# A change to a kernel

A Trainium2 kernel in Tile. Each change is traced through the code before it is run; then its result is given, and at the end why.

## The inputs

From the reference program:

~~~python
D_MODEL = 1024
BATCH = 1
SEQ = 1024
DEPTH = 1
CHUNK = 64
Q_BLOCK = 128
MLA_WIDTH = D_MODEL // 2
MLA_V_DIM = 64
MLA_HEADS = MLA_WIDTH // MLA_V_DIM
MLA_QK_NOPE = 64
MLA_QK_ROPE = 32
MLA_Q_RANK = D_MODEL // 4
MLA_KV_RANK = D_MODEL // 8
ROPE_THETA = 10000.0
GDN_WIDTH = D_MODEL // 4
GDN_HEAD_DIM = 64
GDN_HEADS = GDN_WIDTH // GDN_HEAD_DIM
GDN_CONV = 4
POOL_WIDTH = D_MODEL - MLA_WIDTH - GDN_WIDTH
POOL_WINDOWS = (2, 4, 8, 16)
POOL_GROUPS = 4
POOL_GROUP_DIM = POOL_WIDTH // POOL_GROUPS
MIX_WIDTH = MLA_WIDTH + GDN_WIDTH + POOL_WIDTH
IN_SIZES = (MLA_Q_RANK, MLA_KV_RANK, MLA_QK_ROPE, GDN_WIDTH, GDN_WIDTH, GDN_WIDTH, GDN_WIDTH, GDN_HEADS, GDN_HEADS, POOL_WIDTH)
IN_PROJ_DIM = sum(IN_SIZES)
N_GROUPS = 4
EXPERTS_PER_GROUP = 8
N_EXPERTS = N_GROUPS * EXPERTS_PER_GROUP
TOP_K = 2
EXPERT_FF = D_MODEL // 4
MOE_BLOCK = 128
DEEPNORM_ALPHA = (2 * DEPTH) ** 0.25
DEEPNORM_BETA = (8 * DEPTH) ** -0.25
LN_EPS = 1e-5
RMS_EPS = 1e-6
F32 = jnp.float32
def setup_inputs(seed=0):
    out = dict(first_inputs(seed))
    for name, value in second_inputs(seed + 1).items():
        if name != "x":
            out[name + "_2"] = value
    return out
def setup_inputs(seed=0):
    import zlib
    import numpy as np
    out = dict(_drawn_inputs(seed))
    spreads = {}
    factors = {'mla_q_norm': 8.0,
     'mla_kv_norm': 6.065,
     'gdn_out_norm': 3.46,
     'pool_scale': 3.654,
     'router_b_group': 8.0,
     'router_b_expert': 8.0,
     'ffn1_norm_2': 2.93,
     'mix_norm_2': 4.642,
     'na_rpb_2': 8.0,
     'ssm_lam_re_2': 64.0,
     'ssm_lam_im_2': 18.203,
     'ssm_log_dt_2': 18.929,
     'ssm_b_re_2': 35.968,
     'ssm_b_im_2': 37.375,
     'ssm_c_re_2': 35.597,
     'ssm_c_im_2': 35.936,
     'ssm_glu_b_2': 64.0,
     'ffn2_norm_2': 3.345,
     'ple_norm_2': 51.744}
    for name, (base, spread) in spreads.items():
        noise = np.random.default_rng([zlib.crc32(name.encode()), seed]).standard_normal(out[name].shape)
        drawn = base * np.exp(spread * noise) if base else spread * noise
        out[name] = __import__('jax').numpy.asarray(drawn.astype(out[name].dtype))
    for name, factor in factors.items():
        out[name] = (out[name] * factor).astype(out[name].dtype)
    return out
~~~

## The kernel

This version passes the check below. Parts that the changes do not touch are left out, as marked.

~~~python
import itertools
import math
from contextlib import ExitStack
import numpy as np
import concourse.bass as bass
import concourse.tile as tile
from concourse import mybir
from concourse._compat import with_exitstack
import concourse._compat as _compat
def _quiet(msg, *args, **kwargs):
    pass
_compat.warn_once_per_call_stack = _quiet
_compat.log.warn_once_per_call_stack = _quiet
F32 = mybir.dt.float32
F32R = mybir.dt.float32r
BF16 = mybir.dt.bfloat16
I32 = mybir.dt.int32
AF = mybir.ActivationFunctionType
ALU = mybir.AluOpType
AX = mybir.AxisListType
PSUM = bass.MemoryType.PSUM
DRAM = bass.MemoryType.DRAM
D = 1024
T = 1024
NH = 512
HEADS = 8
NEG = -1.0e30
ALPHA = 2.0 ** 0.25
CAP = 104
LN_EPS = 1e-5
RMS_EPS = 1e-6
# ... lines 32 to 34 left out
    same = (p[:, None] // 64) == (p[None, :] // 64)
# ... lines 36 to 86 left out
VEC = {}
def _vec(name, width):
    VEC[name] = (sum(w for _, w in VEC.values()), width)
# ... lines 90 to 93 left out
NVEC = sum(w for _, w in VEC.values())
# ... lines 95 to 99 left out
    def put(name, a):
        s, w = VEC[name]
        v[:, s:s + w] = a
# ... lines 103 to 197 left out
def kernel_body(ctx: ExitStack, tc: tile.TileContext, I, C, out, taps=None, stop=99):
    nc = tc.nc
    taps = taps or {}
    sb = ctx.enter_context(tc.tile_pool(name="sb", bufs=1))
    pp = ctx.enter_context(tc.tile_pool(name="pp", bufs=1, space=PSUM))
    dr = ctx.enter_context(tc.tile_pool(name="dr", bufs=1, space=DRAM))
    def unit(tag, bufs):
        return lambda name="u", dt=F32: sb.tile([128, NH], dt, name=name, tag=tag, bufs=bufs)
    tA, tB, tC, tD, tE, tW = (unit(n, k) for n, k in (("A", 26), ("B", 16), ("C", 8), ("D", 10), ("E", 8), ("W", 12)))
    def raw(name="raw", cols=1024):
        return sb.tile([128, cols], F32, name=name, tag="raw", bufs=3)
    def tmp(name="tmp"):
        return sb.tile([128, NH], F32, name=name, tag="tmp", bufs=4)
    def tmpG(name="tmpG"):
        return sb.tile([128, NH], F32, name=name, tag="tmpG", bufs=2)
    def sub(name, cols=1024):
        return sb.tile([128, cols], F32, name=name, tag="sub", bufs=2)
    def bank(tag, bufs):
        return lambda name="b": pp.tile([128, NH], F32, name=name, tag=tag, bufs=bufs)
    bkA, bkP, bkB = bank("bA", 3), bank("bP", 3), bank("bB", 2)
    def small(cols, name, dt=F32, bufs=2):
        return sb.tile([128, cols], dt, name=name, tag=f"s_{name}", bufs=bufs)
    def const(cols, name, dt=F32):
        return sb.tile([128, cols], dt, name=name)
    def late(cols, name):
        return sb.tile([128, cols], F32, name=name, tag="late", bufs=2)
    def tap(name, dst, src):
        if name in taps:
            nc.sync.dma_start(dst(taps[name]), src)
# ... lines 227 to 229 left out
    ident, strict, lowerT, before, run64, tot0, tot1, ropesel = (s[:, i * 128:(i + 1) * 128] for s in (sq, sq1) for i in range(4))
    ones = const(128, "ones")
    nc.vector.memset(ones, 1.0)
    def vec(name, j, w=1):
        s = VEC[name][0]
        return vecs[:, s + j:s + j + w]
    half = lambda h: slice(h * NH, (h + 1) * NH)
    def hilo(hi, lo, src):
        nc.scalar.copy(hi, src)
        return nc.vector.tensor_sub(lo, src, hi.bitcast(F32)).ins
    def parts(hi, lo):
        return lambda a, n: (hi[:, a:a + n], lo[:, a:a + n])
    def mm3(ps, wh, wl, xh, xl, s, e, pin=False):
        i = nc.tensor.matmul(ps, wh, xh, start=s, stop=False)
        if pin:
            tc.keep_in_program_order(i)
        nc.tensor.matmul(ps, wh, xl, start=False, stop=False)
        nc.tensor.matmul(ps, wl, xh, start=False, stop=e)
    class W2:
        def __init__(self, src, cols, alloc=None, eng=None, stage=None, pin=False, scale=None, later=False):
            r = (stage or raw)("raw")
            i = (eng or nc.sync).dma_start(r[:, :cols], src)
            if pin:
                tc.keep_in_program_order(i)
            self.parts, self.todo = [], (r, cols, alloc, scale)
            if not later:
                self.split()
        def split(self):
            r, cols, alloc, scale = self.todo
            for s in range(0, cols, NH):
                n = min(NH, cols - s)
                hi, lo = (alloc or tW)("wh", F32R), (alloc or tW)("wl", F32R)
                if scale:
                    nc.gpsimd.tensor_mul(r[:, s:s + n], r[:, s:s + n], scale[s // NH])
                hilo(hi[:, :n], lo[:, :n], r[:, s:s + n])
                self.parts.append((hi, lo))
        def __call__(self, a, n):
            hi, lo = self.parts[a // NH]
            a %= NH
            return hi[:, a:a + n], lo[:, a:a + n]
    def rstd_rows(ps_ms, n, dim, eps):
        x = small(n, f"rx{n}", bufs=2)
        nc.vector.tensor_scalar(x, ps_ms, 1.0 / dim, eps, op0=ALU.mult, op1=ALU.add)
        return inverse_root(x, n)
    def inverse_root(x, n, s=None, r=None):
        s = small(n, f"rs{n}", bufs=2) if s is None else s
        nc.scalar.activation(s, x, AF.Sqrt)
        r = small(n, f"rr{n}", bufs=2) if r is None else r
        nc.vector.reciprocal(r, s)
        nc.vector.tensor_mul(s, r, r)
        nc.vector.tensor_mul(s, s, x)
        nc.vector.tensor_scalar(s, s, -0.5, 1.5, op0=ALU.mult, op1=ALU.add)
        nc.vector.tensor_mul(r, r, s)
        return r
    def sum_squares(srcs, bank, eng=nc.vector):
        acc = tmp("acc")
        for i, s in enumerate(srcs):
            if i == 0:
                nc.scalar.activation(acc, s, AF.Square)
            else:
                t = tmp("sqt")
                nc.scalar.activation(t, s, AF.Square)
                eng.tensor_add(acc, acc, t)
        for j in range(4):
            nc.tensor.matmul(bank[:, j:j + 1], acc[:, j * 128:(j + 1) * 128], ones[:, 0:1], start=True, stop=True)
    def bcast_rows(cols, bank):
        for j in range(4):
            nc.tensor.matmul(bank[:, j * 128:(j + 1) * 128], cols[:, j:j + 1].to_broadcast([128, 128]), ident,
                             start=True, stop=True)
# ... lines 299 to 325 left out
    def load(k):
        xk, wr_ = (tB("xk"), tB("xk")), tB("wk")
        for h in range(2):
            queue(xk[h], I["xT"][k * 128:(k + 1) * 128, half(h)])
        queue(wr_[:, 0:384], I["w_in_k"][k])
        return xk, wr_
# ... lines 332 to 340 left out
        wh, wl = tW("wkh", F32R), tW("wkl", F32R)
# ... lines 342 to 355 left out
    def proj_fm(j, h, w):
        b = bkA()
        for k in range(8):
            mm3(b, *w(k * 128, 128), *hT[k, h], k == 0, k == 7)
        return b
    def w_in_tile(j):
        return W2(I["w_in_fm"][j].rearrange("p k f -> p (k f)"), 1024)
    for i, s in enumerate((sq, sq1)):
        nc.scalar.dma_start(s, C["sq"][:, 4 * i:4 * i + 4].rearrange("p a b -> p (a b)"))
    modrows = dr.tile([4, 1024], F32, name="modrows")
# ... lines 366 to 383 left out
        def finish():
            b = bkB()
            nc.tensor.matmul(b[0:1, :], ones[:, 0:1], acc, start=True, stop=True)
            nc.vector.scalar_tensor_tensor(bm[0:1, :], b[0:1, :], 0.0 if i == 1 else 1.0, bm[0:1, :], op0=ALU.add, op1=ALU.add)
            nc.sync.dma_start(modrows[i:i + 1, half(h)], bm[0:1, :])
        return finish
    def mod_run():
        for i in range(4):
            for h in range(2):
                f = mod_rows(i, h)
                yield
                f()
        yield
# ... lines 397 to 453 left out
    def gate_sums():
        b = bkB()
        for i, m in enumerate((run64, tot0, tot1)):
            nc.tensor.matmul(b[:, i * 32:(i + 1) * 32], m, gg, start=True, stop=True)
        nc.vector.tensor_copy(gc, b[:, 0:32])
        nc.scalar.activation(egc, gc, AF.Exp)
        for r, i in ((slice(0, 64), 1), (slice(64, 128), 2)):
            nc.vector.tensor_sub(kds[r], b[r, i * 32:(i + 1) * 32], gc[r])
        nc.scalar.activation(kds, kds, AF.Exp)
        nc.scalar.activation(egl0, b[:, 32:64], AF.Exp)
        nc.scalar.activation(egl1, b[:, 64:96], AF.Exp)
        nc.vector.tensor_mul(bge, beta, egc)
# ... lines 466 to 489 left out
    d_blk = dr.tile([3, 128, 1024], F32, name="d_blk")
    d_qk = dr.tile([8, 128, NH], F32, name="d_qk")
    d_kq = dr.tile([8, 128, NH], F32, name="d_kq")
    Am, kb = {}, {}
    def chunk_matrices(t):
        al = tB if t < 4 else tA
# ... lines 496 to 511 left out
        E, X = al("E"), al("X")
# ... lines 513 to 555 left out
    def step():
        for f in itertools.islice(side, 1):
            f()
    yT = dr.tile([D, T], F32, name="yT")
    def store_yT(row, h, ps, scale=None, alloc=tmp):
        y = alloc("yo")
        if scale is None:
            nc.scalar.copy(y, ps)
        else:
            nc.scalar.mul(y, ps, scale)
        nc.sync.dma_start(yT[row * 128:(row + 1) * 128, half(h)], y)
        tap("yT", lambda a: a[row * 128:(row + 1) * 128, half(h)], y)
# ... lines 568 to 602 left out
    def pool_mix(j):
        for h in range(2):
            b = bkA()
            nc.tensor.matmul(b, mixes[j][0], mixes[j][1][:, half(h)], start=True, stop=True)
            store_yT(6 + j, h, b, vec("pool_scale", j))
# ... lines 608 to 667 left out
        t_ = tmp("cn")
# ... lines 669 to 680 left out
        hi, lo = ckn[t // 4]
        s = slice((t % 4) * 128, (t % 4 + 1) * 128)
        wh, wl = wv(0, 512)
# ... lines 684 to 693 left out
        t_ = tmpG("fs")
# ... lines 695 to 733 left out
    S, S_ = {}, late(512, "S")
# ... lines 735 to 777 left out
    def state_norm():
        for i in range(4):
            s_ = tmpG("sq")
            nc.scalar.activation(s_, oo[i], AF.Square)
            nc.vector.tensor_reduce(so[:, i * 8:(i + 1) * 8], h8(s_), axis=AX.X, op=ALU.add)
        ro = rstd_rows(so, 32, 64.0, RMS_EPS)
        for i in range(4):
            nc.vector.tensor_mul(h8(oo[i]), h8(oo[i]), ro[:, i * 8:(i + 1) * 8, None].to_broadcast([128, 8, 64]))
            (nc.gpsimd, nc.vector)[i % 2].tensor_mul(oo[i], oo[i], zs[i])
    def state_out():
        for h in range(2):
            for j in range(2):
                b = bkB()
                for t in range(4):
                    nc.tensor.transpose(b[:, t * 128:(t + 1) * 128],
                                        oo[2 * h + t // 2][:, (t % 2) * 256 + j * 128:(t % 2) * 256 + (j + 1) * 128], ident)
                hi, lo = tA("yh", F32R), tA("yl", F32R)
                hilo(hi, lo, b)
                yt[4 + j, h] = parts(hi, lo)
                if "yT" in taps:
                    store_yT(4 + j, h, b, alloc=tmpG)
    def brow(src, i, alloc, eng=None):
        a = [alloc("row") for _ in range(2)]
        for h in range(2):
            (eng or nc.scalar).dma_start(a[h], src[i:i + 1, half(h)].to_broadcast([128, NH]))
        return a
    xr1 = [dr.tile([T, NH], F32, name=f"xr1{n}") for n in range(2)]
    gt1, w_half = [], {}
    def wo_load(n):
        if n == 0:
            gt1.extend(brow(modrows, 0, tA))
            for k in (6, 7):
                for h in range(2):
                    yt[k, h] = W2(yT[k * 128:(k + 1) * 128, half(h)], NH, tA, stage=sub)
        w_half[n] = [W2(I["w_out"][k * 128:(k + 1) * 128, half(n)], NH, tB, stage=sub, scale=gt1[n:]) for k in range(4, 8)]
    def wo_first(n, t):
        x_ = tmpG("x_")
        nc.sync.dma_start(x_, I["x"][t * 128:(t + 1) * 128, half(n)])
        b = bkB()
        for k in range(4):
            mm3(b, *yt[4 + k, t // 4]((t % 4) * 128, 128), *w_half[n][k](0, NH), k == 0, k == 3)
        nc.vector.scalar_tensor_tensor(x_, x_, ALPHA, b, op0=ALU.mult, op1=ALU.add)
        nc.sync.dma_start(xr1[n][t * 128:(t + 1) * 128, :], x_)
# ... lines 821 to 825 left out
    SPLIT = {1: [1], 2: [2], 3: [3], 4: [4], 5: [3, 2], 6: [3, 3], 7: [4, 3], 8: [4, 4]}
    ym, hq, P_, PT, cur = {}, {}, {}, {}, {}
    def head_in(hd):
        w = W2(I["w_qk"][hd], 320)
        qT, kT = {}, {}
        for h in range(2):
            b = bkA()
            for j in range(2):
                mm3(b, *w(j * 128, 128), *cqn[j, h], j == 0, j == 1)
            t_ = tmp("q")
            nc.vector.tensor_mul(t_, b, RT[h])
            qT[h] = (tD("qh", F32R), tD("ql", F32R))
            hilo(*qT[h], t_)
            b = bkA()
            mm3(b[0:64, :], *w(256, 64), *ckn[h], True, True)
            kT[h] = kr[hd % 2, h]
            hilo(kT[h][0][0:64, :], kT[h][1][0:64, :], b[0:64, :])
        hq[hd] = qT, kT, small(8, "rsum")
    def scores(hd, qb):
# ... lines 845 to 848 left out
        for n in SPLIT[qb + 1]:
            b = bkA("sc")
            c = 0
            while c < n:
                kk = k0 + c
                m = min(n - c, 4 - kk % 4)
                kh, kl = (a[:, (kk % 4) * 128:(kk % 4 + m) * 128] for a in kT[kk // 4])
                mm3(b[:, c * 128:(c + m) * 128], qh, ql, kh, kl, True, kk + m < qb + 1)
                c += m
            k0 += n
            banks.append((b, n))
        b, n = banks[-1]
        nc.tensor.matmul(b[:, n * 128 - 64:n * 128], mrow[0:1, 0:128], mrow[0:1, 128:192], start=False, stop=True)
# ... lines 862 to 869 left out
        P = []
        for i, (b, n) in enumerate(banks):
            p_ = tE("P")
            nc.scalar.activation(p_[:, 0:n * 128], b[:, 0:n * 128], AF.Exp, bias=nb, scale=scale, accum_out=sm[:, i:i + 1])
            P.append((p_, n))
        if len(banks) == 2:
            nc.vector.tensor_add(sm[:, 0:1], sm[:, 0:1], sm[:, 1:2])
        nc.vector.reciprocal(rsum[:, qb:qb + 1], sm[:, 0:1])
        P_[hd, qb] = P
    def turn(hd, qb):
        o = []
        for i, (p_, n) in enumerate(P_.pop((hd, qb))):
            b = bkP("pt")
            for c in range(n):
                nc.tensor.transpose(b[:, c * 128:(c + 1) * 128], p_[:, c * 128:(c + 1) * 128], ident)
            pt = tmp("PT")
            if (qb + i) % 2:
                nc.scalar.copy(pt[:, 0:n * 128], b[:, 0:n * 128])
            else:
                nc.vector.tensor_copy(pt[:, 0:n * 128], b[:, 0:n * 128])
            o += [pt[:, c * 128:(c + 1) * 128] for c in range(n)]
        PT[hd, qb] = o
    def weigh(hd, qb):
        for kk, pt in enumerate(PT.pop((hd, qb))):
            nc.tensor.matmul(cur["bo"][:, qb * 64:(qb + 1) * 64], pt, vt[kk][:, hd * 64:(hd + 1) * 64], start=kk == 0, stop=kk == qb)
    def head_out(hd):
        bo, rsum = cur["bo"], hq.pop(hd)[2]
        if hd % 2 == 0:
            cur["ym"] = [tE("ym") for h in range(2)]
# ... lines 899 to 903 left out
        if hd % 2 == 1:
            for h in range(2):
# ... lines 906 to 908 left out
                if hd > 3:
                    al = tB if hd < 7 else tD
                    hi, lo = al("yh", F32R), al("yl", F32R)
                    hilo(hi, lo, b)
                    yt[hd // 2, h] = parts(hi, lo)
                if hd < 4 or "yT" in taps:
                    store_yT(hd // 2, h, b)
    between = {39: state_norm, 47: state_out, 41: lambda: wo_load(0), 51: lambda: wo_load(1)}
    firsts = [(n, t) for n in range(2) for t in range(8)]
    order = [(hd, qb) for hd in range(8) for qb in (7, 0, 6, 1, 5, 2, 4, 3)]
    LEAD, TURN = 2, 1
# ... lines 920 to 942 left out
    if stop <= 2:
        return
    wo = [W2(I["w_out"][k * 128:(k + 1) * 128, :], 1024, (tW, tW, tW, tC)[k], scale=gt1) for k in range(4)]
    for i in range(10, 16):
        wo_first(*firsts[i])
    lg, lb, sc2, sh2 = brow(I["rows"], 4, tE), brow(I["rows"], 5, tE), brow(modrows, 2, tE), brow(modrows, 1, tE)
    for n in range(2):
# ... lines 950 to 954 left out
        nc.scalar.mul(lb[n], lb[n], ALPHA)
    wr = late(288, "wr")
    nc.scalar.dma_start(wr, I["w_router"].rearrange("p k c -> p (k c)"))
    br = const(36, "br")
    nc.scalar.dma_start(br, I["b_router"][0:1, :].to_broadcast([128, 36]))
# ... lines 960 to 962 left out
    h2d = [dr.tile([T, NH], F32, name=f"h2d{n}") for n in range(2)]
    r1d = [dr.tile([T, NH], F32, name=f"r1d{n}") for n in range(2)]
    bl = bkB("bl")
    def wo_last(t):
        xr = raw("xr")
        for n in range(2):
            nc.sync.dma_start(xr[:, half(n)], xr1[n][t * 128:(t + 1) * 128, :])
        st, mv, nm = small(12, "st"), small(2, "mv"), small(1, "nm")
        for n in range(2):
            b = bkA()
            for k in range(4):
                mm3(b, *yt[k, t // 4]((t % 4) * 128, 128), *wo[k](n * NH, NH), k == 0, k == 3)
            nc.vector.tensor_add(xr[:, half(n)], xr[:, half(n)], b)
            nc.vector.bn_stats(st[:, n * 6:(n + 1) * 6], xr[:, half(n)])
        nc.vector.bn_aggr(mv, st.rearrange("p (h c) -> p h c", h=2))
        rs = rstd_rows(mv[:, 1:2], 1, 1.0, LN_EPS)
        nc.vector.scalar_tensor_tensor(nm, mv[:, 0:1], -1.0, rs, op0=ALU.mult, op1=ALU.mult)
        h2 = [tD("h2") for _ in range(2)]
        for n in range(2):
            x = tD("x1")
            nc.scalar.activation(x, xr[:, half(n)], AF.Identity, bias=nm, scale=rs)
            nc.vector.tensor_mul(h2[n], x, sc2[n])
            nc.vector.tensor_add(h2[n], h2[n], sh2[n])
            nc.sync.dma_start(h2d[n][t * 128:(t + 1) * 128, :], h2[n])
            nc.gpsimd.tensor_mul(x, x, lg[n])
            nc.gpsimd.tensor_add(x, x, lb[n])
            nc.sync.dma_start(r1d[n][t * 128:(t + 1) * 128, :], x)
            tap("x1", lambda a: a[t * 128:(t + 1) * 128, half(n)], x)
        return h2
    def router(t, h2):
        for h in range(2):
            b = bkP()
            for k in range(4):
                nc.tensor.transpose(b[:, k * 128:(k + 1) * 128], h2[h][:, k * 128:(k + 1) * 128], ident)
            hT_ = tmp("h2T")
            nc.scalar.copy(hT_, b)
            for k in range(4):
                kk = 4 * h + k
                nc.tensor.matmul(bl[:, t * 36:(t + 1) * 36], hT_[:, k * 128:(k + 1) * 128], wr[:, kk * 36:(kk + 1) * 36],
                                 start=kk == 0, stop=kk == 7)
    def load_weights(e, part, down=None, lo=tA, wide=None):
        ws = []
        for name in part:
            src = I["moe_w_" + name][bass.ds(e * 128, 128), :]
            if name != "down":
                w = [tA("wr") for _ in range(4)]
            else:
                w = wide() if wide else [t_[:, half(i)] for t_ in (raw("wr"), sub("wr")) for i in range(2)]
            for i in range(4):
                tc.keep_in_program_order(nc.sync.dma_start(w[i], src[:, half(i)]))
            ws.append((w, (tB, tB) if name == "gate" else (tB, lo) if name == "up" else (down or tW,) * 2))
        return ws
    def split_weights(ws, eng=None):
        o = []
        for w, (ah, al) in ws:
            hi, lo = [], []
            for i in range(4):
                hi.append(ah("wh", F32R))
                lo.append(al("wl", F32R))
                nc.scalar.copy(hi[i], w[i])
                (eng or (nc.gpsimd if i == 3 else nc.vector)).tensor_sub(lo[i], w[i], hi[i].bitcast(F32))
            o.append(lambda a, n, hi=hi, lo=lo: (hi[a // NH][:, a % NH:a % NH + n], lo[a // NH][:, a % NH:a % NH + n]))
        return o
    loaded, gathered = {}, {}
    LO0 = tD
    def expert_loads(e, part=("gate", "up", "down")):
        if e < 32:
            loaded[e] = loaded.get(e, []) + load_weights(e, part, None, LO0 if e == 0 else tA, wide3 if e == 3 else None)
    def wide3():
        r = raw("wr")
        return [r[:, half(i)] for i in range(2)] + [tmpG("wr") for _ in range(2)]
    last = None
    for t in range(8):
        h2 = wo_last(t)
        if last:
            router(*last)
        last = t, h2
        if t in (1, 3):
            expert_loads(t // 2, ("gate", "up"))
    early = {0: split_weights(loaded[0], nc.gpsimd)}
    router(*last)
    for e in range(2):
        expert_loads(e, ("down",))
    expert_loads(2)
    expert_loads(3)
    if stop <= 3:
        return
    pages, room = [], [0]
    def ctile(name, cols, dt=F32):
        if dt != F32:
            return const(cols, name, dt)
        if room[0] < cols:
            pages.append(tE("page"))
            room[0] = NH
        room[0] -= cols
        return pages[-1][:, NH - room[0] - cols:NH - room[0]]
    v3 = lambda a, n: a.rearrange("p (t c) -> p t c", t=8)
    V = nc.vector
    L = ctile("L", 288)
    V.tensor_add(v3(L, 36), v3(bl[:, 0:288], 36), br[:, None, :].to_broadcast([128, 8, 36]))
    L3 = v3(L, 36)
    def first_max(z, n, name):
        m, d, o, q = ctile(name + "m", 8), ctile(name + "d", 8 * n), ctile(name + "o", 8 * n), ctile(name + "q", 8)
        V.tensor_reduce(m, z, axis=AX.X, op=ALU.max)
        V.tensor_sub(v3(d, n), z, m[:, :, None].to_broadcast([128, 8, n]))
        V.tensor_scalar(o, d, 0.0, None, op0=ALU.is_equal)
        V.tensor_mul(v3(o, n), v3(o, n), desc8[:, None, 8 - n:8].to_broadcast([128, 8, n]))
        V.tensor_reduce(q, v3(o, n), axis=AX.X, op=ALU.max)
        V.tensor_tensor(v3(o, n), v3(o, n), q[:, :, None].to_broadcast([128, 8, n]), op=ALU.is_equal)
        return m, d, o
    _, gd, og = first_max(L3[:, :, 0:4], 4, "g")
# ... lines 1074 to 1081 left out
    m1_, _, o1 = first_max(v3(sel, 8), 8, "e")
    V.scalar_tensor_tensor(sel, o1, NEG, sel, op0=ALU.mult, op1=ALU.add)
    m2_, _, o2 = first_max(v3(sel, 8), 8, "f")
# ... lines 1085 to 1092 left out
    O = [tE(f"O{a}") for a in range(2)]
# ... lines 1094 to 1114 left out
    for a in range(2):
        pm, p_ = tE("pm"), ctile(f"pos{a}", 8)
        V.tensor_mul(pm[:, 0:256], O[a][:, 0:256], bp[:, 0:256])
        V.tensor_reduce(p_, v3(pm[:, 0:256], 32), axis=AX.X, op=ALU.add)
        pos.append(p_)
    bt = bkB("bt")
    for t in range(8):
        for a in range(2):
            R, W = tmp("R")[:, 0:CAP], Rw[a][:, t * 64:(t + 1) * 64]
            V.tensor_scalar(R, iota[:, 0:CAP], pos[a][:, t:t + 1], None, op0=ALU.is_equal)
            nc.tensor.matmul(bt[0:CAP, 0:64], R, W, start=t + a == 0, stop=t + a == 8)
    def slot_rows(ps, n, src, dst):
        f = small(n, f"sr{n}")
        r = slice(0, CAP)
        i = V.tensor_scalar(src[r], ps, -1.0, 0.0, op0=ALU.add, op1=ALU.max)
        V.tensor_scalar(f[r], ps, 0.5, beyond[r], op0=ALU.is_lt, op1=ALU.mult)
        V.scalar_tensor_tensor(dst[r], ps, -1.0, f[r], op0=ALU.add, op1=ALU.add)
        return i.ins
    table, dest, wslot = ctile("table", 32, I32), ctile("dest", 32, I32), const(32, "wslot")
    tabled = slot_rows(bt[0:CAP, 0:32], 32, table, dest)
    V.tensor_copy(wslot[0:CAP], bt[0:CAP, 32:64])
    with tc.issue_after(tabled):
        xb, xend, zero = ctile("xb", 32), ctile("xend", 32), ctile("zero", 32)
        V.memset(zero, 1.0)
        V.tensor_scalar(xb, cnt, float(CAP), None, op0=ALU.is_gt)
# ... lines 1140 to 1146 left out
        for a in range(2):
# ... lines 1148 to 1157 left out
            V.scalar_tensor_tensor(sf, e_, float(CAP), p_, op0=ALU.mult, op1=ALU.add)
            slotf.append(sf)
    XMAX = (2 * T - 2) // CAP
    def gather(rows):
        xg = [tD("xg") for _ in range(2)]
        for n in range(2):
            nc.gpsimd.indirect_dma_start(out=xg[n][0:CAP, :], out_offset=None, in_=h2d[n],
                                         in_offset=bass.IndirectOffsetOnAxis(ap=rows[0:CAP, :], axis=0))
        return xg
    def expert_up(xg, ws):
        xT = []
        for h in range(2):
            b = bkB()
            for k in range(4):
                nc.tensor.transpose(b[:, k * CAP:(k + 1) * CAP], xg[h][0:CAP, k * 128:(k + 1) * 128], ident[0:CAP, 0:CAP])
            hi, lo = (tC(n_, F32R)[:, 0:4 * CAP] for n_ in ("xTh", "xTl"))
            hilo(hi, lo, b[:, 0:4 * CAP])
            xT.append((hi, lo))
        b = bkA()
        for i, w in enumerate(ws[:2]):
            for k in range(8):
                c = slice((k % 4) * CAP, (k % 4 + 1) * CAP)
                mm3(b[0:CAP, i * 256:(i + 1) * 256], xT[k // 4][0][:, c], xT[k // 4][1][:, c], *w(k * 256, 256), k == 0, k == 7)
        a_ = tmp("a")[0:CAP]
        nc.scalar.activation(a_[:, 0:256], b[0:CAP, 0:256], AF.Silu)
        V.tensor_mul(a_[:, 0:256], a_[:, 0:256], b[0:CAP, 256:512])
        return a_
    def expert_down(a_, wd, dst, ws):
        b = bkB()
        for f in range(2):
            nc.tensor.transpose(b[:, f * CAP:(f + 1) * CAP], a_[:, f * 128:(f + 1) * 128], ident[0:CAP, 0:CAP])
        ah, al = (tD(n_, F32R)[:, 0:2 * CAP] for n_ in ("ah", "al"))
        hilo(ah, al, b[:, 0:2 * CAP])
        for n in range(2):
            b = bkP()[0:CAP]
            for f in range(2):
                c = slice(f * CAP, (f + 1) * CAP)
                mm3(b, ah[:, c], al[:, c], *wd(f * 1024 + n * NH, NH), f == 0, f == 1)
            y = tmp("y")[0:CAP]
            V.scalar_tensor_tensor(y, b, ws[0:CAP], gt2[n][0:CAP], op0=ALU.mult, op1=ALU.mult)
            nc.gpsimd.indirect_dma_start(out=r1d[n], out_offset=bass.IndirectOffsetOnAxis(ap=dst[0:CAP, :], axis=0), in_=y,
                                         in_offset=None, bounds_check=T - 1, oob_is_err=False, compute_op=ALU.add)
    gathered[0] = gather(table[:, 0:1])
    gt2 = brow(modrows, 3, tE, nc.gpsimd)
    with tc.issue_after(routed.ins), tc.issue_after(tabled):
        early[0].extend(split_weights(loaded[0][2:], nc.gpsimd))
        early[1] = split_weights(loaded[1], nc.vector)
    for e in range(33):
        if 0 < e < 32:
            gathered[e] = gather(table[:, e:e + 1])
        if e == 0:
            continue
        e -= 1
        if e > 1:
            expert_loads(e + 2)
        ws = early.pop(e) if e in early else split_weights(loaded.pop(e))
        up = expert_up(gathered.pop(e), ws), ws[2], dest[:, e:e + 1], wslot[:, e:e + 1]
        if e:
            expert_down(*last)
        last = up
    expert_down(*last)
    def ffn_weights(i, f, alloc=None):
        return [W2(I[f"ffn{i}{c}"][f].rearrange("p k f -> p (k f)"), 1024, al) for c, al in (("_g", None), ("_u", alloc))]
    ws0 = ffn_weights(1, 0)
    ple_d = dr.tile([D, T], F32, name="ple_d")
    pr_ = {}
    for k in range(2):
        for h in range(2):
            pr_[k, h] = tW("pT")
            nc.sync.dma_start(pr_[k, h], I["pT"][k * 128:(k + 1) * 128, half(h)])
    for q in range(4):
        pr_[q] = tC("pw")
        nc.sync.dma_start(pr_[q].rearrange("p (d c) -> p d c", d=2), I["ple_w_proj"][2 * q:2 * q + 2].rearrange("d p k f -> p d (k f)"))
    def ple_products():
        ps = {}
        o = itertools.chain((tA for _ in range(6)), (tD for _ in range(10)))
        for n, r in pr_.items():
            hi, lo = ps[n] = tB("ph", F32R), tB("pl", F32R)
            nc.scalar.copy(hi, r)
            nc.gpsimd.tensor_sub(lo, r, hi.bitcast(F32))
        for q in range(4):
            for h in range(2):
                yield
                for d in range(2):
                    b = (bkA, bkP)[d]()
                    for k in range(2):
                        c = slice(d * 256 + k * 128, d * 256 + (k + 1) * 128)
                        mm3(b, *(x_[:, c] for x_ in ps[q]), *ps[k, h], k == 0, k == 1)
                    y = next(o)("py")
                    nc.scalar.copy(y, b)
                    nc.scalar.dma_start(ple_d[(2 * q + d) * 128:(2 * q + d + 1) * 128, half(h)], y)
    kx, kx128 = const(1, "kx"), const(1, "kx128")
    V.memset(kx, 0.0)
    V.memset(kx128, 32.0 * CAP)
    xrow = const(1, "xrow")
    with tc.For_i(0, nc.values_load(nextra[0:1, 0:1], min_val=0, max_val=XMAX)) as ik:
        t_ = tmpG("xe")
        V.tensor_scalar(t_[:, 0:32], xend, kx, None, op0=ALU.is_le)
        V.tensor_reduce(xrow, t_[:, 0:32], axis=AX.X, op=ALU.add)
        wrow = small(1, "wrow", I32)
        V.tensor_copy(wrow, xrow)
        bt = bkB("bt")
        for t in range(8):
            for a in range(2):
                R = tmp("R")
                V.tensor_scalar(R[:, 0:CAP], iota[:, 0:CAP], kx128, slotf[a][:, t:t + 1], op0=ALU.add, op1=ALU.is_equal)
                V.tensor_copy(R[:, 128:129], place[:, t:t + 1])
                V.tensor_copy(R[:, 129:130], pw[:, a * 8 + t:a * 8 + t + 1])
                nc.tensor.matmul(bt[0:CAP, 0:2], R[:, 0:CAP], R[:, 128:130], start=t + a == 0, stop=t + a == 8)
        xrows, xdest, xws = small(1, "xrows", I32), small(1, "xdest", I32), small(1, "xws")
        slot_rows(bt[0:CAP, 0:1], 1, xrows, xdest)
        V.tensor_copy(xws[0:CAP], bt[0:CAP, 1:2])
        V.tensor_scalar_add(kx, kx, 1.0)
        V.tensor_scalar_add(kx128, kx128, float(CAP))
        xe = nc.values_load(wrow[0:1, 0:1], engines=[mybir.EngineType.SP], min_val=0, max_val=31)
        ws = split_weights(load_weights(xe, ("gate", "up", "down"), tA))
        expert_down(expert_up(gather(xrows), ws), ws[2], xdest, xws)
    def rms(srcs):
        b = bkB("ssq")
        sum_squares(srcs, b, nc.gpsimd)
        return rms_rows(b)
    def rms_rows(b):
        r4 = rstd_rows(b[:, 0:4], 4, D, RMS_EPS)
        b = bkB("rst")
        bcast_rows(r4, b)
        rb = late(NH, "rb")
        nc.scalar.copy(rb, b)
        return rb, r4
    gain2, bias2 = const(8, "gain2"), const(8, "bias2")
    V.tensor_mul(gain2, vec("ln2_g", 0, 8), vec("ffn1", 0, 8))
    V.tensor_mul(bias2, vec("ln2_b", 0, 8), vec("ffn1", 0, 8))
    rT, xr2, t2, sq_sum, normed = {}, {}, {}, {}, {}
    x_d = dr.tile([D, T], F32, name="x_d")
    G_ORDER = (0, 4, 1, 5, 2, 6, 3, 7)
    def second_loads():
        for t in range(8):
            for n in range(2):
                xr2[t, n] = tA("xr2")
                tc.keep_in_program_order(nc.sync.dma_start(xr2[t, n], r1d[n][t * 128:(t + 1) * 128, :]))
    class Seven:
        def __init__(self):
            self.x = {}
            self.rest = itertools.chain((tA for _ in range(26)), (None for _ in range(4)), (tD for _ in range(10)))
            self.half_ = None
        def tiles(self, name):
            if name in ("B11", "T1"):
                return tB("xh", F32R), tB("xl", F32R)
            o = []
            for _ in range(2):
                al = next(self.rest)
                if al:
                    o.append(al("x7", F32R))
                elif self.half_ is None:
                    p = sb.tile([128, 1024], F32R, name="x7", tag="sub", bufs=2)
                    o.append(p[:, half(0)])
                    self.half_ = p[:, half(1)]
                else:
                    o.append(self.half_)
                    self.half_ = None
            return o
        def put(self, name, g, t_, hi_from=None):
            hi, lo = self.x[name, g] = self.tiles(name)
            if hi_from:
                hi_from(hi)
            else:
                nc.scalar.copy(hi, t_)
            return (nc.gpsimd if name in ("T4",) else V).tensor_sub(lo, t_, hi.bitcast(F32)).ins
        def sums(self, g, val, sub_):
            a = tmpG("T1")
            sub_(a, 0, 1, val(0, 0))
            self.put("T1", g, a)
            self.put("B22", g, val(1, 1))
            b = tmpG("T2")
            sub_(b, 1, 1, a)
            self.put("T2", g, b)
            a = tmpG("T4")
            sub_(a, 1, 0, b)
            self.put("T4", g, a)
            a = tmpG("T3")
            sub_(a, 1, 1, val(0, 1))
            self.put("T3", g, a)
# ... lines 1339 to 1378 left out
    def later_rms(acc):
        b = bkB("ssq")
        for j in range(4):
            nc.tensor.matmul(b[:, j:j + 1], acc[:, j * 128:(j + 1) * 128], ones[:, 0:1], start=True, stop=True)
        return rms_rows(b)
    def norm_split(r, g, h):
        o = []
        for k in range(8):
            al = tA if h * 16 + 2 * k < 26 else tE
            hi, lo = al("hnh", F32R), al("hnl", F32R)
            nc.scalar.mul(hi, r[k, h], vec(g, k))
            V.scalar_tensor_tensor(lo, r[k, h], vec(g, k), hi.bitcast(F32), op0=ALU.mult, op1=ALU.subtract)
            o.append((hi, lo))
        return (o,) + rms([r[k, h] for k in range(8)])
    def norm_seven(r, g, h, X):
        for k in G_ORDER:
            if h == 0:
                hi, lo = X.x["B11" if k < 4 else "B21", k % 4] = X.tiles("B11" if k < 4 else "B21")
                nc.scalar.mul(hi, r[k, h], vec(g, k))
                V.scalar_tensor_tensor(lo, r[k, h], vec(g, k), hi.bitcast(F32), op0=ALU.mult, op1=ALU.subtract)
            elif k >= 4:
                def val(j, l):
                    t_ = tmp("hn")
                    V.tensor_scalar_mul(t_, r[k - 4 + 4 * j, l], vec(g, k - 4 + 4 * j))
                    return t_
# ... lines 1404 to 1406 left out
    def feed_forward(i, X, entry, after, ws0=None):
        name = f"ffn{i}"
        act_d = dr.tile([22, 2, 128, NH], F32, name=name + "_act")
        src = lambda f, c: I[name + "_" + c][f].rearrange("p k f -> p (k f)")
        rb = {}
        def gated(f, h, g, u):
            nc.scalar.activation(g, g, AF.Silu)
            nc.gpsimd.tensor_mul(g, g, u)
            nc.sync.dma_start(act_d[f, h], g)
        s1 = {}
        def first_half(f, ws):
            s1[f] = raw("s1")
            gu = []
            for j, bk in enumerate((bkA, bkP)):
                for m in range(2):
                    yield
                    b = bk("b1")
                    for k in range(4):
                        mm3(b, *ws[m](j * NH + k * 128, 128), *X.x[("B11", "B21")[j], k], k == 0, k == 3, f == 1 and j == 1)
                    if j == 0:
                        nc.scalar.copy(s1[f][:, half(m)], b)
                    else:
                        gu.append(tE("gu"))
                        V.tensor_add(gu[m], s1[f][:, half(m)], b)
            yield
# ... lines 1432 to 1434 left out
        def second_half():
            bs = {(f, m): (bkA, bkP)[f]("b2") for f in range(2) for m in range(2)}
            for k in range(4):
                yield
                for j in range(2):
                    for (f, m), b in bs.items():
                        mm3(b, *ws[f][m](j * NH + k * 128, 128), *X.x[("T1", "B22")[j], k], j + k == 0, j + k == 4)
            pair_loads(1, 0)
            yield
# ... lines 1444 to 1451 left out
        NAMES = ("A11", "S2", "A12", "S3", "S1", "A22", "S4")
        MOVING = ("B11", "T2", "B21", "T3", "T1", "T4", "B22")
        blocks, ops = {}, {}
        def pair_loads(p, m):
            o = blocks[p, m] = {}
            for i_ in range(2):
                s = src(2 * p + i_, "gu"[m])
                if m:
                    r = raw("wu")
                    nc.sync.dma_start(r, s)
                for j in range(2):
                    if m == 0:
                        t_ = tE("wg")
                        nc.sync.dma_start(t_, s[:, half(j)])
                    o[f"A{i_ + 1}{j + 1}"] = r[:, half(j)] if m else t_
        def pair_sums(p):
            for n, a, b_, op in (("S1", "A21", "A22", 1), ("S2", "S1", "A11", 0), ("S3", "A11", "A21", 0), ("S4", "A12", "S2", 0)):
                for m in range(2):
                    o = blocks[p, m]
                    o[n] = tC(n)
                    (nc.gpsimd.tensor_add if op else nc.gpsimd.tensor_sub)(o[n], o[a], o[b_])
        def operand(n):
            p, q, m = n
            hi, lo = ops[n] = tW("wh", F32R), tW("wl", F32R)
            hilo(hi, lo, blocks[p, m][NAMES[q]])
        prods = [(p, q, m) for p in range(1, 11) for q in range(7) for m in range(2)]
        AHEAD = 5
        s_, u2, u3, c_ = {}, {}, {}, {}
        def product(n):
            p, q, m = n
            b = (bkA, bkP)[m]()
            hi, lo = ops.pop(n)
            for k in range(4):
                c = slice(k * 128, (k + 1) * 128)
                mm3(b, hi[:, c], lo[:, c], *X.x[MOVING[q], k], k == 0, k == 3)
            if q == 0:
                s_[m] = tmpG("s1")
                nc.scalar.copy(s_[m], b)
            elif q == 1:
                u2[m] = tmp("u2")
                V.tensor_add(u2[m], s_[m], b)
            elif q == 3:
                u3[m] = tmp("u3")
                V.tensor_add(u3[m], u2[m], b)
# ... lines 1496 to 1504 left out
        def w2(f, c, al):
            return W2(src(f, c), 1024, al)
        ws = [ws0 or [w2(0, c, tW) for c in "gu"]]
        def start_pair():
            ws.append([W2(src(1, c), 1024, al, later=True) for c, al in (("g", tW), ("u", tE))])
            yield from first_half(0, ws[0])
            for w in ws[1]:
                w.split()
            yield from first_half(1, ws[1])
# ... lines 1514 to 1545 left out
        QA, QB = ("A11", "A12", "S2", "S3", "A22", "S1", "S4"), ("B11", "B21", "T2", "T3", "T4", "T1", "B22")
        spare = itertools.cycle((tmp, tmp, tmp, tmp, tmpG, tmpG))
        def down_sums(ps, q):
            for n, a, op, b_, to in {0: (("T3", "B22", 0, "B12", "B12"), ("S3", "A11", 0, "A21", "A21"),
                                         ("T2", "T3", 1, "B11", None), ("S2", "A22", 0, "S3", None)),
                                     1: (("T4", "B21", 0, "T2", "B21"), ("T1", "B22", 0, "T2", "B11"),
                                         ("S1", "S2", 1, "A11", "A11"), ("S4", "A12", 0, "S2", "A12"))}.get(q, ()):
                for p in ps:
                    o = blocks[p]
                    t_ = o[to] if to else next(spare)(n)
                    (nc.gpsimd.tensor_add if op else nc.gpsimd.tensor_sub)(t_, o[a], o[b_])
                    o[n] = t_
        def down_operands(ps, q):
            for p in ps:
                hi, lo = tW("wh", F32R), tW("wl", F32R)
                hilo(hi, lo, blocks[p][QA[q]])
                xh, xl = tB("ah", F32R), tB("al", F32R)
                hilo(xh, xl, blocks[p][QB[q]])
                ops[p, q] = hi, lo, xh, xl
            down_sums(ps, q)
        acc, r = {}, {}
        def down_products(ps, q, first):
            o = [ops.pop((p, q)) for p in ps]
            for d in range(4):
                b = (bkA, bkP)[d % 2]()
                c = slice(d * 128, (d + 1) * 128)
                for n, (hi, lo, xh, xl) in enumerate(o):
                    mm3(b, hi[:, c], lo[:, c], xh, xl, n == 0, n == len(o) - 1)
                if first:
                    acc[q, d] = (tA if len(acc) < 26 else tE)("acc")
                    nc.scalar.copy(acc[q, d], b)
                else:
                    V.tensor_add(acc[q, d], acc[q, d], b)
        def residual(h, ds):
            for d in ds:
                r[d, h] = (tD if h else tC)("r")
                nc.scalar.dma_start(r[d, h], x_d[d * 128:(d + 1) * 128, half(h)])
        def join(eng, to, a):
            for d in range(4):
                eng.tensor_add(acc[to, d], acc[to, d], acc[a, d])
        def settle(q, i_, h):
            for d in range(4):
                V.scalar_tensor_tensor(r[d + 4 * i_, h], acc[q, d], 0.5, r[d + 4 * i_, h], op0=ALU.mult, op1=ALU.add)
# ... lines 1589 to 1644 left out
    def run(steps, n=99):
        for _ in itertools.islice(steps, n):
            pass
# ... lines 1648 to 1678 left out
        def __init__(self, alloc):
            self.alloc, self.room = alloc, 0
        def __call__(self, cols):
            if self.room < cols:
                self.page, self.room = self.alloc("page"), NH
            self.room -= cols
            return self.page[:, NH - self.room - cols:NH - self.room]
    TWO_PI = 2.0 * math.pi
    MAGIC = 12582912.0
# ... lines 1688 to 1705 left out
    def reduce_angle(pg, b):
        n, r = pg(32), pg(32)
        V.tensor_scalar(n, b, 1.0 / TWO_PI, None, op0=ALU.mult)
        V.tensor_scalar(n, n, MAGIC, None, op0=ALU.add)
        V.tensor_scalar(n, n, MAGIC, None, op0=ALU.subtract)
        hi = 6.28125
        mid = f32(np.float32(np.round((TWO_PI - hi) * 2 ** 20) / 2 ** 20))
        lo = TWO_PI - hi - mid
        V.scalar_tensor_tensor(r, n, -hi, b, op0=ALU.mult, op1=ALU.add)
        V.scalar_tensor_tensor(r, n, -mid, r, op0=ALU.mult, op1=ALU.add)
        V.scalar_tensor_tensor(r, n, -lo, r, op0=ALU.mult, op1=ALU.add)
        return r
    PI_ = 3.1415925
    halfpi = const(1, "halfpi")
    V.memset(halfpi, math.pi / 2)
    def sincos(pg, b):
        r, s_, c_ = reduce_angle(pg, b), pg(32), pg(32)
        V.tensor_scalar(r, r, -PI_, PI_, op0=ALU.max, op1=ALU.min)
        nc.scalar.activation(s_, r, AF.Sin)
        nc.scalar.activation(c_, r, AF.Abs)
        nc.scalar.activation(c_, c_, AF.Sin, scale=-1.0, bias=halfpi)
        return r, s_, c_
    d_mi = dr.tile([8, 2, 128, NH], F32, name="d_mi")
    d_cr = dr.tile([8, 2, 128, NH], F32, name="d_cr")
    d_ph = dr.tile([8, 2, 128, NH], F32, name="d_ph")
    d_kd = dr.tile([32, 16, 15, 16], F32, name="d_kd")
    r8s = const(32, "r8s")
    def ssm_prepare():
# ... lines 1734 to 1791 left out
        CD = [sub("cd") for _ in range(2)]
# ... lines 1793 to 1799 left out
    def ssm_block(st, dirn, blk, kt):
        PR, PIm, Bb, Ct, _, CD = st
# ... lines 1802 to 1807 left out
        def cmul(re, im, a, b, pr, pi, neg):
            x_ = tmpG("x_")
            nc.gpsimd.tensor_mul(v4(re), mt(a), pr)
            nc.gpsimd.tensor_mul(v4(x_), mt(b), pi)
            nc.gpsimd.tensor_sub(re, re, x_)
            x_ = tmpG("x_")
            V.tensor_mul(v4(im), mt(a), pi)
            V.tensor_mul(v4(x_), mt(b), pr)
            if neg:
                V.scalar_tensor_tensor(im, im, -1.0, x_, op0=ALU.mult, op1=ALU.subtract)
            else:
                V.tensor_add(im, im, x_)
        M = [tB("M") for _ in range(2)]
# ... lines 1821 to 1827 left out
        R = [tB("CR") for _ in range(2)]
# ... lines 1829 to 1881 left out
    r_d = dr.tile([D, T], F32, name="r_d")
# ... lines 1883 to 1885 left out
    qk_d = dr.tile([1024, T], F32, name="qk_d")
    s_d = dr.tile([NH, 8, 128], F32, name="s_d")
    g_d = dr.tile([2048, T], F32, name="g_d")
    def proj2(src, j, h, w):
        b = bkA()
        for k in range(8):
            mm3(b, *w(k * 128, 128), *un[h][0][k], k == 0, k == 7)
        return b
# ... lines 1894 to 1917 left out
    def gate_out(j, h, y):
        nc.scalar.activation(y, y, AF.Sigmoid)
        nc.sync.dma_start(g_d[j * 128:(j + 1) * 128, half(h)], y)
    def block_sums(g, late):
# ... lines 1922 to 1927 left out
        def times(j, l):
            o = tmpG("hn")
            nc.scalar.mul(o, x[j, l], vec("mix", g + 4 * j))
            return o
        def less(j, l, a, n_=None):
            o = tE("T")
            V.scalar_tensor_tensor(o, x[j, l], vec("mix", g + 4 * j), a, op0=ALU.mult, op1=ALU.subtract)
            if n_:
                X7[n_, g] = al = [{"T1": tA, "T4": tD}.get(n_, tB)("x7", F32R) for _ in range(2)]
                hilo(*al, o)
            return o
# ... lines 1939 to 1972 left out
        hi, lo = ops7[p, q] = tW("wh", F32R), tW("wl", F32R)
# ... lines 1974 to 1980 left out
        hi, lo = ops7.pop((p, q))
# ... lines 1982 to 1987 left out
        elif q in (1, 3):
# ... lines 1989 to 2006 left out
    for q in range(4):
# ... lines 2008 to 2019 left out
        X = {}
# ... lines 2021 to 2064 left out
        by = (bkB("ye"), bkB("yo"))
# ... lines 2066 to 2186 left out
    NA_LEAD = 3
# ... lines 2188 to 2230 left out
        ws = W2(I["w_ssm_out"][d].rearrange("p k f -> p (k f)"), NH)
# ... lines 2232 to 2247 left out
    def mix_out(d, h, w, rr):
        b = bkP()
        for k in range(8):
            mm3(b, *w(k * 128, 128), *ms[k, h], k == 0, k == 7)
        r2[d, h] = (tD if h else tC)("r2")
        V.tensor_add(r2[d, h], rr, b)
        nc.sync.dma_start(x_d[d * 128:(d + 1) * 128, half(h)], r2[d, h])
        tap("h4T", lambda a: a[d * 128:(d + 1) * 128, half(h)], r2[d, h])
# ... lines 2256 to 2265 left out
    def second_entry(rb, pair, pair2):
        rb.update(enumerate(rb2))
        run(pair)
        run(pair2)
# ... lines 2270 to 2297 left out
    def turned(t, n, al):
        b = al()
        for k in range(4):
            nc.tensor.transpose(b[:, k * 128:(k + 1) * 128], r2[4 * n + k, t // 4][:, (t % 4) * 128:(t % 4 + 1) * 128], ident)
        return b
    for ts in ((0, 1, 2, 3), (4, 5), (6, 7)):
        h, n_ = ts[0] // 4, len(ts) * 128
# ... lines 2305 to 2327 left out
def kernel(**inputs):
# ... lines 2329 to 2333 left out
    ap = {k: nc.dram_tensor(k, a.shape, mybir.dt.from_np(a.dtype), kind="ExternalInput").ap()
          for k, a in arrays.items()}
    out = nc.dram_tensor("out_0_dram", (1, T, D), F32, kind="ExternalOutput").ap()
# ... lines 2337 to 2342 left out
~~~

## The check

Each version is built for the chip and then run in the instruction-level simulator with its race detector on. The run must end, and the outputs must be finite and agree with the reference within bounds. A version can fail by a data race, a semaphore race, a deadlock, NaN or inf, wrong values, a read of memory that it has not written, or a refusal by the build. The simulator fills memory that was never written with NaN and refuses most reads of bytes that still belong to an earlier tile. Tile gives a tile its slot at its first write; tiles of one tag take their slots in the order in which the code first writes them, while other ready work may be reordered; a deadlock over slots is found when the kernel is built.

## Change 1, to the kernel above

~~~diff
--- before.py
+++ after.py
@@ -1000,37 +1000,40 @@
                 kk = 4 * h + k
                 nc.tensor.matmul(bl[:, t * 36:(t + 1) * 36], hT_[:, k * 128:(k + 1) * 128], wr[:, kk * 36:(kk + 1) * 36],
                                  start=kk == 0, stop=kk == 7)
-    def load_weights(e, part, down=None, lo=tA, wide=None):
+    def wide(n):
+        o = []
+        for al in ((raw, raw), (raw, sub), (sub, None))[n]:
+            t_ = al("wr") if al else None
+            o += [t_[:, half(i)] if al else tmpG("wr") for i in range(2)]
+        return o
+    def load_weights(e, part, n=1):
         ws = []
         for name in part:
             src = I["moe_w_" + name][bass.ds(e * 128, 128), :]
-            if name != "down":
-                w = [tA("wr") for _ in range(4)]
-            else:
-                w = wide() if wide else [t_[:, half(i)] for t_ in (raw("wr"), sub("wr")) for i in range(2)]
+            w = wide(n) if name == "down" else [tA("wr") for _ in range(4)]
             for i in range(4):
                 tc.keep_in_program_order(nc.sync.dma_start(w[i], src[:, half(i)]))
-            ws.append((w, (tB, tB) if name == "gate" else (tB, lo) if name == "up" else (down or tW,) * 2))
+            ws.append((w, {"gate": (tB, tB), "up": UP}.get(name)))
         return ws
     def split_weights(ws, eng=None):
         o = []
-        for w, (ah, al) in ws:
+        for w, al in ws:
+            if al is None:
+                o.append(lambda a, n, w=w: w[a // NH][:, a % NH:a % NH + n])
+                continue
             hi, lo = [], []
             for i in range(4):
-                hi.append(ah("wh", F32R))
-                lo.append(al("wl", F32R))
+                hi.append(al[0]("wh", F32R))
+                lo.append(al[1]("wl", F32R))
                 nc.scalar.copy(hi[i], w[i])
                 (eng or (nc.gpsimd if i == 3 else nc.vector)).tensor_sub(lo[i], w[i], hi[i].bitcast(F32))
             o.append(lambda a, n, hi=hi, lo=lo: (hi[a // NH][:, a % NH:a % NH + n], lo[a // NH][:, a % NH:a % NH + n]))
         return o
     loaded, gathered = {}, {}
-    LO0 = tD
+    UP = tW, tW
     def expert_loads(e, part=("gate", "up", "down")):
         if e < 32:
-            loaded[e] = loaded.get(e, []) + load_weights(e, part, None, LO0 if e == 0 else tA, wide3 if e == 3 else None)
-    def wide3():
-        r = raw("wr")
-        return [r[:, half(i)] for i in range(2)] + [tmpG("wr") for _ in range(2)]
+            loaded[e] = loaded.get(e, []) + load_weights(e, part, e % 3)
     last = None
     for t in range(8):
         h2 = wo_last(t)
@@ -1044,7 +1047,7 @@
     for e in range(2):
         expert_loads(e, ("down",))
     expert_loads(2)
-    expert_loads(3)
+    expert_loads(3, ("gate", "up"))
     if stop <= 3:
         return
     pages, room = [], [0]
@@ -1186,13 +1189,13 @@
         b = bkB()
         for f in range(2):
             nc.tensor.transpose(b[:, f * CAP:(f + 1) * CAP], a_[:, f * 128:(f + 1) * 128], ident[0:CAP, 0:CAP])
-        ah, al = (tD(n_, F32R)[:, 0:2 * CAP] for n_ in ("ah", "al"))
-        hilo(ah, al, b[:, 0:2 * CAP])
+        aT = tD("aT")[:, 0:2 * CAP]
+        nc.scalar.copy(aT, b[:, 0:2 * CAP])
         for n in range(2):
             b = bkP()[0:CAP]
             for f in range(2):
                 c = slice(f * CAP, (f + 1) * CAP)
-                mm3(b, ah[:, c], al[:, c], *wd(f * 1024 + n * NH, NH), f == 0, f == 1)
+                nc.tensor.matmul(b, aT[:, c], wd(f * 1024 + n * NH, NH), start=f == 0, stop=f == 1)
             y = tmp("y")[0:CAP]
             V.scalar_tensor_tensor(y, b, ws[0:CAP], gt2[n][0:CAP], op0=ALU.mult, op1=ALU.mult)
             nc.gpsimd.indirect_dma_start(out=r1d[n], out_offset=bass.IndirectOffsetOnAxis(ap=dst[0:CAP, :], axis=0), in_=y,
@@ -1208,8 +1211,9 @@
         if e == 0:
             continue
         e -= 1
-        if e > 1:
-            expert_loads(e + 2)
+        if e:
+            expert_loads(e + 2, ("down",)) if e > 0 else None
+            expert_loads(e + 3, ("gate", "up"))
         ws = early.pop(e) if e in early else split_weights(loaded.pop(e))
         up = expert_up(gathered.pop(e), ws), ws[2], dest[:, e:e + 1], wslot[:, e:e + 1]
         if e:
@@ -1270,7 +1274,7 @@
         V.tensor_scalar_add(kx, kx, 1.0)
         V.tensor_scalar_add(kx128, kx128, float(CAP))
         xe = nc.values_load(wrow[0:1, 0:1], engines=[mybir.EngineType.SP], min_val=0, max_val=31)
-        ws = split_weights(load_weights(xe, ("gate", "up", "down"), tA))
+        ws = split_weights(load_weights(xe, ("gate", "up", "down")))
         expert_down(expert_up(gather(xrows), ws), ws[2], xdest, xws)
     def rms(srcs):
         b = bkB("ssq")
~~~

### Trace

**Step 1. The hunks.**
- H1: new `wide(n)`: down-weight staging from (raw, raw), (raw, sub) or (sub, two tmpG). Down weights carry allocator `None`; up uses `UP`.
- H2: `split_weights` passes down weights through unsplit, so the staging tile is the matmul operand.
- H3: `UP = tW, tW` replaces (tB, tD/tA); `n = e % 3`; `wide3` is removed.
- H4: before routing, expert 3 loads only gate and up.
- H5: `expert_down` uses `aT` (tD, F32), one scalar copy and one matmul per (n, f), banks bkB and bkP.
- H6: loop trip e ≥ 1 loads down(e+2), then gate/up(e+3).
- H7: the For_i body calls `load_weights` with default `n=1`.

**Step 2. H1, H2, H5: operands.** `wd(f * 1024 + n * NH, NH)` gives `w[2f+n][:, 0:512]`, the same columns as before. The matmul is fp32 [128,104] by fp32 [128,512], both in SBUF, into `b[0:CAP]` of one bank. `start` at f=0 opens the only group in that tile. The scalar copy writes `aT[:, 0:208]`, and the slices `c` read exactly 0:104 and 104:208. Legal and fully written.

**Step 3. H4, H6: list contents.** `loaded[3]` gets gate/up before the loop and down at e=1. `loaded[4]` gets gate/up at e=1 and down at e=2. `loaded[31]` gets gate/up at e=28 and down at e=29. Each list is [gate, up, down] when popped, so `ws[2]` is the down weight. `split_weights(loaded[0][2:])` returns only the pass-through lambda.

**Step 4. Staging slots for down weights.** raw has 3 slots, sub 2, tmpG 2.
- down0 takes raw×2, down1 raw+sub, down2 sub+tmpG×2: every slot of all three tags.
- These are now freed by `expert_down` matmuls, not by the split.
- Earlier holders: `xr` of t=5..7 (raw) is read inside `wo_last`; the tmpG and sub tiles of `wo_first`/`wo_load` are finished.
- down3 (raw×2, trip e=1) needs down0's slots. `expert_down(0)` is traced later in trip 1, after split(1) is already done and `expert_up(1)`.
- In general down(e+2) waits for `expert_down(e-1)`, traced in the same trip e. For tags: down4 needs raw and sub of down1; down5 needs sub and tmpG of down2.

Does `expert_down(e-1)` depend on a pinned sync DMA queued after down(e+2)? It needs `a_` of e-1, down(e-1), `gt2` (gpsimd queue), tD, tmp and banks. Trip e also needs gate/up(e), loaded three trips earlier. Only gate/up(e+3) sits behind the waiting DMA, and it is first read in trip e+3. No cycle in the steady state. Routing between line 1050 and the loop: the printed lines use tE, tmp and const; lines 1074–1157 are partly left out and not guessed at.

**Step 5. tW as `UP`, first use.** Is tW (12 slots) free when `early = {0: split_weights(loaded[0], nc.gpsimd)}` is traced?

`wo = [W2(..., 1024, (tW, tW, tW, tC)[k], scale=gt1) ...]` puts 4 tiles each for k=0..2 into tW: all 12 slots. They are read by `mm3(..., *wo[k](n * NH, NH), ...)` through `wo_last(7)`. The split is traced after the t loop, so up0's 8 tiles wait for `wo_last(7)`'s matmuls. Those need `xr` for t=7 (raw, freed by earlier `wo_last`), `yt` and bkA. The loads gate/up(0,1) are pinned on sync at t=1 and t=3 and use tA as before. None of these depends on the split, so up0 gets its slots.

**Step 6. tW, second use.** `early[1] = split_weights(loaded[1], nc.vector)` is traced before the loop, while up0 holds 8 tW slots.
- up1 needs 8: hi0, lo0, hi1, lo1 fit in the 4 free slots. hi2 onward wait for `expert_up(0)`'s matmuls to release up0.
- gate1 needs 8 tB. gate0 holds 8 of 16; before the change gate0 and up0's hi held 12, so gate1's third pair waited on `expert_up(0)` in the same way. Pressure on tB is now lower.

Does `expert_up(0)` need anything that waits behind hi2? It needs `gather(table[:, 0:1])` (2 tD), transposes into bkB, `hilo` into tC (scalar and vector), then the matmuls. The tC slots: wo[3] held 4 and is released after `wo_last(7)`. The scalar and vector work of that `hilo` is ready work on other tags, which Tile may place ahead of the stalled tW write. `issue_after` only orders the split after `routed` and `tabled`, not `expert_up` after the split. The first-write order within tW (up0, up1, up2) matches the release order. The wait resolves.

**Step 7. tA count.** Staging now only: 8 tA per expert, freed at its split. tA has 26 slots.
- Before the loop: gate/up of 0–3 is 32 tiles. Expert 0's 8 are freed by the early split; 1–3 hold 24 ≤ 26.
- Other holders at t=1 and t=3: `gt1` (2, released once `wo` is scaled), `yt[4..7]` in tA (16, released after `wo_first` 15). These precede the t loop. `yt[0..1]` come from lines 920–942, left out. The gate/up loads there are unchanged in count and place, and up1's lo no longer takes tA.
- Trip e=1: gate/up(4) needs 8 with 2 and 3 live (16) and expert 1 split: 24.
- Trip e=2: gate/up(5) is traced before split(2): 2, 3, 4 hold 24, so two tiles fit and six wait for split(2). split(2) reads tiles already loaded. It needs tB (gate1 live, gate0 freed) and tW (4 free, the rest after `expert_up(1)`, traced earlier). It completes without the stalled DMA.
- The last such load is at e=28, with the same pattern.

**Step 8. tD, tmp, banks.** tD holds `xg` for two or three experts (4–6) and `aT` (1 instead of 2), and no longer up0's lo: within 10. The `tmp` and bank sequence is unchanged.

**Step 9. After the loop.** Last down loads: 29 (n=2), 30 (n=0), 31 (n=1). `ws0 = ffn_weights(1, 0)` stages two raw tiles; they wait for `expert_down(30)`, traced earlier. It splits into 8 tW, and `pr_` pT takes 4 more: 12.

**Step 10. H7: tW inside `For_i`.** The body's split now needs 8 tW for up. Before the change the body passed `down=tA` and used no tW. Which of the 12 tW tiles are live across the loop?
- `ws0` is written before the loop (`split()` runs at construction) and read by `first_half(0, ws[0])` in `feed_forward`, traced after the loop.
- `pr_[k, h]` (4 tW) are written by DMA before the loop. They are read in `ple_products`, a generator only defined before the loop; no printed line between its definition and `with tc.For_i` runs it.

So all 12 slots belong to tiles whose readers come after the loop. Could the writes of `ws0` and pT be put off instead? Tiles of tag W are first written in code order, so they precede the body's `hi.append(al[0]("wh", F32R))` for up. The body's first tW write, `nc.scalar.copy(hi[0], w[0])`, has no free slot. A release needs post-loop readers, and those cannot run inside the loop body. Even with the 4 pT tiles released, 8 held plus 8 needed exceeds 12. The trip count is a run-time value, but the body is scheduled at build regardless of it.

Of the body's other tags, these fit: tA 8, tB 8, raw+sub for down, tC 4 beside the four `pw` tiles, tD 3.

**Step 11. Weighing.** Operands, indices and the main expert loop close. The `For_i` body needs 8 tW slots while `ws0` and pT hold all 12 until after the loop. This is certain on every schedule and is met at build as a deadlock over slots. No value or race fault comes earlier. The forecast is a deadlock found when the kernel is built.

Verdict before the run: it deadlocks (chance of passing: 4 in 100).

### Result

The version deadlocked.

~~~text
DeadlockException: Deadlock detected!
Tile wh_12455 (needed by I-12299, BassTileLoopBlock from kernel.py::1257) is waiting for a slot of tag 'W' of pool 'sb' (bufs=12); all of that tag's slots are held by pT_12264, pT_12266, pT_12268, pT_12270, wh_12245, wh_12249, wh_12255, wh_12259, wl_12246, wl_12250, wl_12256, wl_12260.
If the tiles on a line above must be live at the same time, raise bufs= for their tag or give some of them another tag.
  line 2341, in kernel: with tile.TileContext(nc, schedule_with_timeline_sim=True) as tc:
~~~

## Trying a fix

Step 10 found it: the eight `wh`/`wl` holders are `ws0`, the four `pT` are `pr_`, and `wh_12455` is the body's first up tile in loop block I-12299. The repair keeps `UP` for the 32 experts and gives the body alone its former `tB`, `tA` pair.

~~~diff
--- before.py
+++ after.py
@@ -1007,5 +1007,5 @@
             o += [t_[:, half(i)] if al else tmpG("wr") for i in range(2)]
         return o
-    def load_weights(e, part, n=1):
+    def load_weights(e, part, n=1, up=None):
         ws = []
         for name in part:
@@ -1014,5 +1014,5 @@
             for i in range(4):
                 tc.keep_in_program_order(nc.sync.dma_start(w[i], src[:, half(i)]))
-            ws.append((w, {"gate": (tB, tB), "up": UP}.get(name)))
+            ws.append((w, {"gate": (tB, tB), "up": up or UP}.get(name)))
         return ws
     def split_weights(ws, eng=None):
@@ -1275,5 +1275,5 @@
         V.tensor_scalar_add(kx128, kx128, float(CAP))
         xe = nc.values_load(wrow[0:1, 0:1], engines=[mybir.EngineType.SP], min_val=0, max_val=31)
-        ws = split_weights(load_weights(xe, ("gate", "up", "down")))
+        ws = split_weights(load_weights(xe, ("gate", "up", "down"), 1, (tB, tA)))
         expert_down(expert_up(gather(xrows), ws), ws[2], xdest, xws)
     def rms(srcs):
~~~

The body now takes no tW slot. It takes 12 of 16 tB, as before the change, and 12 of 26 tA against 20 then; raw and sub use is unchanged in count. The message names only tag W and the build had reached the loop, so the main experts' slots should close. A fault after the loop or in the fp32 down products could have been hidden, but their operands and indices were recounted without one. Chance of passing: 88 in 100.

The patched version passed the check.

The run confirms that keeping tW out of the `For_i` body removes the deadlock, and that nothing after the loop and none of the unsplit down products that ran fails the check; the patched version was not run on a chip. The trip count of the `For_i` is a run-time value, so the pass does not show whether its body ran. The patch cures the fault. It gives up only tW for the body's up weights: the 32 experts keep `UP`, and down weights stay unsplit everywhere.

## Why change 1 failed

Two rules decide: tiles of one tag are first written in code order, as the check states, and a slot returns only after all uses of its tile. The body waited for a slot whose readers come after the loop. `ws0` and `pT` held the same slots across the loop in the original kernel; what protected it was that the body took no tW, with up split into tB and tA and down into tA.

On a chip. The build stops while the instructions are being ordered, so no program exists and nothing reaches a chip.

The trace in hindsight. Step 10 decided it, and it holds. One detail of step 5 is false: the `mm3` matmuls of `wo_last(7)` read `yt` and `wo`, not `xr` of t=7, which the `tensor_add` after them reads first.

Step 10's claim that the readers follow the loop rested on left-out call sites of `feed_forward` and `ple_products`; the listed holders agree with it. No run tested its side argument, "8 held plus 8 needed exceeds 12". Step 4 left the unprinted routing lines open, and its list of the printed ones omits `small` and `bkB`, which does not touch its staging count. Step 7 guessed where `yt[0..1]` are made.

Because tW is written in code order, holders from `ws0` and `pT` show that every earlier up split got and released its slots, which settles the slot waits of steps 5 and 6. The patched version's pass agrees.

To carry over. When a change moves a shared helper's tiles to another pool tag, check every call site, including those inside `For_i`. Count the slots of that tag held by tiles written before the loop and still used in it or after it.
